# A change to a kernel

A Trainium2 kernel in Tile. Each change is traced through the code before it is run; then its result is given, and at the end why.

## The inputs

From the reference program:

~~~python
D_MODEL = 2048
BATCH = 1
SEQ = 512
DEPTH = 1
HEAD_DIM = 128
N_HEADS = D_MODEL // HEAD_DIM
N_HEADS_A = N_HEADS // 2
N_HEADS_B = N_HEADS - N_HEADS_A
WIDTH_A = N_HEADS_A * HEAD_DIM
WIDTH_B = N_HEADS_B * HEAD_DIM
DIL_CONFIGS = ((128, 1), (512, 4), (2048, 16))
DIL_BLOCK = 128
NSA_KV_GROUPS = 2
NSA_HPG = N_HEADS_B // NSA_KV_GROUPS
KV_WIDTH_B = NSA_KV_GROUPS * HEAD_DIM
CMP_BLOCK = 32
CMP_STRIDE = 16
CMP_HIDDEN = 2 * HEAD_DIM
SEL_BLOCK = 64
SEL_TOP_N = 16
SEL_FORCED_LOCAL = 2
SEL_Q_CHUNK = 64
FORCE_BONUS = 1.0e3
WIN_SIZE = 512
WIN_BLOCK = 128
N_GATES = 3
FFN_HIDDEN = -(-(8 * D_MODEL) // (3 * 256)) * 256
RMS_EPS = 1e-6
NEG_INF = -1e30
COL_SIZES = (WIDTH_A, WIDTH_A, WIDTH_A,
             WIDTH_B,
             KV_WIDTH_B, KV_WIDTH_B,
             KV_WIDTH_B, KV_WIDTH_B,
             KV_WIDTH_B, KV_WIDTH_B,
             N_HEADS_B * N_GATES)
P_IN = sum(COL_SIZES)
kernel_name = "hybrid_dilated_nsa_swiglu_block"
def setup_inputs(seed: int = 0) -> dict:
    key = jax.random.key(seed)
    ks = jax.random.split(key, 20)
    f32 = jnp.float32
    nrm = lambda k, shape, fan_in: jax.random.normal(k, shape, f32) * (fan_in ** -0.5)
    gain = lambda k, shape: 1.0 + 0.02 * jax.random.normal(k, shape, f32)
    return {
        "x": jax.random.normal(ks[0], (BATCH, SEQ, D_MODEL), f32),
        "norm1_g": gain(ks[1], (DEPTH, D_MODEL)),
        "w_in": nrm(ks[2], (DEPTH, D_MODEL, P_IN), D_MODEL),
        "cmp_pe_k": 0.1 * jax.random.normal(ks[3], (DEPTH, CMP_BLOCK, HEAD_DIM), f32),
        "cmp_w1_k": nrm(ks[4], (DEPTH, CMP_BLOCK * HEAD_DIM, CMP_HIDDEN), CMP_BLOCK * HEAD_DIM),
        "cmp_w2_k": nrm(ks[5], (DEPTH, CMP_HIDDEN, HEAD_DIM), CMP_HIDDEN),
        "cmp_pe_v": 0.1 * jax.random.normal(ks[6], (DEPTH, CMP_BLOCK, HEAD_DIM), f32),
        "cmp_w1_v": nrm(ks[7], (DEPTH, CMP_BLOCK * HEAD_DIM, CMP_HIDDEN), CMP_BLOCK * HEAD_DIM),
        "cmp_w2_v": nrm(ks[8], (DEPTH, CMP_HIDDEN, HEAD_DIM), CMP_HIDDEN),
        "grp_norm_a": gain(ks[9], (DEPTH, WIDTH_A)),
        "grp_norm_b": gain(ks[10], (DEPTH, WIDTH_B)),
        "w_out": nrm(ks[11], (DEPTH, WIDTH_A + WIDTH_B, D_MODEL), WIDTH_A + WIDTH_B),
        "norm2_g": gain(ks[12], (DEPTH, D_MODEL)),
        "w_gate": nrm(ks[13], (DEPTH, D_MODEL, FFN_HIDDEN), D_MODEL),
        "w_up": nrm(ks[14], (DEPTH, D_MODEL, FFN_HIDDEN), D_MODEL),
        "w_down": nrm(ks[15], (DEPTH, FFN_HIDDEN, D_MODEL), FFN_HIDDEN),
        "final_g": gain(ks[16], (D_MODEL,)),
    }
def setup_inputs(seed=0):
    import zlib
    import numpy as np
    out = dict(_drawn_inputs(seed))
    spreads = {}
    factors = {'norm1_g': 2.71,
     'cmp_pe_k': 8.0,
     'grp_norm_a': 15.389,
     'grp_norm_b': 15.802,
     'norm2_g': 5.2,
     'final_g': 8.433,
     'cmp_pe_v': 3.109}
    for name, (base, spread) in spreads.items():
        noise = np.random.default_rng([zlib.crc32(name.encode()), seed]).standard_normal(out[name].shape)
        drawn = base * np.exp(spread * noise) if base else spread * noise
        out[name] = __import__('jax').numpy.asarray(drawn.astype(out[name].dtype))
    for name, factor in factors.items():
        out[name] = (out[name] * factor).astype(out[name].dtype)
    return out
~~~

## The kernel

This version passes the check below. Parts that the changes do not touch are left out, as marked.

~~~python
import math
from collections import deque
from contextlib import ExitStack
import numpy as np
import concourse.bass as bass
import concourse.tile as tile
from concourse import mybir
from concourse._compat import with_exitstack
F32 = mybir.dt.float32
F32R = mybir.dt.float32r
AF = mybir.ActivationFunctionType
OP = mybir.AluOpType
S = 512
D = 2048
KB = D // 128
HD = 128
NH = 8
FF = 5632
FB = FF // 128
PH = 4
NPH = FB // PH
PASS2 = tuple(8 * b + a for a in range(8) for b in range(2))
EPS = 1e-6
BIG = 1e30
CLOSE = (1, 2, 3, 4)
OFF_QA, OFF_KA, OFF_VA, OFF_QB = 0, 1024, 2048, 3072
OFF_KC, OFF_VC, OFF_KS, OFF_VS, OFF_KW, OFF_VW, OFF_G = 4096, 4352, 4608, 4864, 5120, 5376, 5632
SM_G1, SM_G2, SM_GF, SM_GA, SM_GB, SM_PK, SM_PV = 0, 16, 32, 48, 56, 64, 96
NSM = 128
NCMP = 31
W1_AFTER = {"ks": (0, 0), "kw": (3, 3), "vs": (3, 3), "vw": (2, 2)}
def plan():
    p = [("c", u) for u in range(8)]
    n = 0
# ... lines 35 to 48 left out
    for half in (1, 0):
        p += [("out", nb, half) for nb in (range(KB) if half else PASS2)]
    p += [("quad", f, q) for f in range(FB) for q in range(4)]
    return p
IN_OFF = {"ks": OFF_KS, "kw": OFF_KW, "vs": OFF_VS, "vw": OFF_VW, "qb": OFF_QB, "qa": OFF_QA,
          "ka": OFF_KA, "va": OFF_VA}
@with_exitstack
def block_kernel(ctx: ExitStack, tc: tile.TileContext, xt, wst, wdn, smalls, wg, w2c, bias, ident_in, out):
    nc = tc.nc
    ctx.enter_context(tc.manual_schedule())
    units = plan()
    pe, act, dve, pool_e, sp = nc.tensor, nc.scalar, nc.vector, nc.gpsimd, nc.sync
    base = ctx.enter_context(tc.tile_pool(name="base", bufs=1))
    wp = ctx.enter_context(tc.tile_pool(name="wp", bufs=1))
    ps = ctx.enter_context(tc.tile_pool(name="ps", bufs=1, space=bass.MemoryType.PSUM))
    sm = base.tile([128, NSM], F32, name="sm")
    ident = base.tile([128, 128], F32, name="ident")
    ones = base.tile([128, 128], F32, name="ones")
    ah = base.tile([128, KB, S], F32R, name="ah")
    al = base.tile([128, KB, S], F32R, name="al")
    dve.memset(ones, 1.0)
    raws = {}
    state = {"dma": 0, "split": 0}
    LA = 4
    def load_to(n):
        while state["dma"] < min(n, len(units)):
            u = state["dma"]
            t = wp.tile([128, 1024], F32, tag="raw", name="raw", bufs=LA)
            sp.dma_start(t, wst[u])
            raws[u] = t
            state["dma"] += 1
    late = {}
    jobs = []
    todo_b = deque()
    lag = deque()
    def wsplit():
        h = wp.tile([128, 512], F32R, tag="wh", name="wh", bufs=5)
        l = wp.tile([128, 512], F32R, tag="wl", name="wl", bufs=5)
        return h, l
    class Job:
        def __init__(self, src, prep=None, post=None, load=None, dst=None):
            self.src, self.prep, self.post, self.load, self.dst = src, prep, post, load, dst
        def first(self):
            if self.load:
                self.load()
            if self.prep:
                self.prep()
            self.h, self.l = self.dst() if self.dst else wsplit()
            act.activation(self.h, self.src(), AF.Copy)
        def second(self):
            dve.tensor_tensor(self.l, self.src(), self.h.bitcast(F32), op=OP.subtract)
            if self.post:
                self.post()
    def half_of(u, k):
        return lambda: raws[u][:, 512 * k:512 * k + 512]
    for u, d in enumerate(units):
        if d[0] != "quad":
            for k in range(2):
                jobs.append(Job(half_of(u, k), load=lambda u=u: load_to(u + 1)))
    n_plain = len(jobs)
    total = n_plain + 14 * FB + KB * NPH
    def split_to(n):
        while state["split"] < min(n + 1, len(jobs)):
            i = state["split"]
            jobs[i].first()
            if i:
                jobs[i - 1].second()
            state["split"] += 1
            if state["split"] == total:
                jobs[i].second()
    def mm3(o, wh, wl, mh, ml, start, stop):
        pe.matmul(o, wh, mh, start=start, stop=False)
        pe.matmul(o, wh, ml, start=False, stop=False)
        pe.matmul(o, wl, mh, start=False, stop=stop)
    pos = {"half": 0}
    side_hook = [lambda: None]
    def next_half():
        i = pos["half"]
        pos["half"] += 1
        split_to(i + (3 if i < len(jobs) - KB - 1 else 4))
        if i < n_plain:
            load_to(i // 2 + LA)
        while lag and lag[0][0] <= i:
            lag.popleft()[1]()
        j = jobs[i]
        return j.h, j.l
    def later(n, f):
        i = len(lag)
        while i and lag[i - 1][0] > pos["half"] + n:
            i -= 1
        lag.insert(i, (pos["half"] + n, f))
    def flush():
        while lag:
            lag.popleft()[1]()
    def run_unit(subs):
        for k in range(2):
            h, l = next_half()
            for s in range(4):
                o, mh, ml, st, sp_ = subs[4 * k + s]
                mm3(o, h[:, 128 * s:128 * s + 128], l[:, 128 * s:128 * s + 128], mh, ml, st, sp_)
                if s % 2:
                    side_hook[0]()
    class Rsqrt:
        def __init__(self, cols, width, eps=None):
            nt = len(cols)
            p = ps.tile([128, 512], F32, tag="misc", name="prs")
            for t, accs in enumerate(cols):
                for i, acc in enumerate(accs):
                    pe.matmul(p[:, 32 * t:32 * t + 32], acc, ones[:, :32], start=(i == 0), stop=(i == len(accs) - 1))
            rs = base.tile([128, 3, 8], F32, tag="rs", name="rs", bufs=2)
            self.v, self.y, self.z = v, y, z = rs[:, 0, :nt], rs[:, 1, :nt], rs[:, 2, :nt]
            if eps is None:
                dve.tensor_scalar(v, p[:, :32 * nt:32], 1.0 / width, EPS, op0=OP.mult, op1=OP.add)
            else:
                dve.scalar_tensor_tensor(v, p[:, :32 * nt:32], 1.0 / width, eps, op0=OP.mult, op1=OP.add)
            act.activation(y, v, AF.Sqrt)
            dve.reciprocal(y, y)
            dve.scalar_tensor_tensor(z, y, -0.5, v, op0=OP.mult, op1=OP.mult)
            dve.tensor_tensor(z, z, y, op=OP.mult)
            dve.scalar_tensor_tensor(y, z, 1.5, y, op0=OP.add, op1=OP.mult)
        def invert(self):
            dve.tensor_tensor(self.z, self.v, self.y, op=OP.mult)
            dve.tensor_scalar(self.v, self.v, EPS, None, op0=OP.mult)
    class Spread:
        def __init__(self, col):
            self.n = col.shape[-1]
            self.r = base.tile([128, 512], F32, tag="r", name="r", bufs=1)
            for t in range(self.n):
                dve.tensor_scalar(self.r[:, 128 * t:128 * t + 128], ident, col[:, t:t + 1], None, op0=OP.mult)
        def __call__(self, copy=True, tag="misc", bufs=1):
            pb = ps.tile([128, 512], F32, tag=tag, name="prb", bufs=bufs)
            for t in range(self.n):
                c = slice(128 * t, 128 * t + 128)
                pe.matmul(pb[:, c], ones, self.r[:, c], start=True, stop=True)
            if not copy:
                return pb
            act.activation(self.r[:, :128 * self.n], pb[:, :128 * self.n], AF.Copy)
            return self.r
    def tokens(*accs):
        return [[a[:, 128 * t:128 * t + 128] for a in accs] for t in range(accs[0].shape[-1] // 128)]
    def split_act(i, src, gain):
        act.activation(ah[:, i, :], src, AF.Copy, scale=gain)
        dve.scalar_tensor_tensor(al[:, i, :], src, gain, ah[:, i, :].bitcast(F32), op0=OP.mult,
                                 op1=OP.subtract)
    attn = ExitStack()
    ap_ = attn.enter_context(tc.tile_pool(name="attn", bufs=1))
    osb = ap_.tile([128, KB, S], F32, name="osb")
    gates = ap_.tile([128, 4, 24], F32, name="gates")
    kc = ap_.tile([128, 160], F32, name="kc")
    acc = ap_.tile([128, 2, S], F32, name="acc")
    dve.memset(kc, 0.0)
    cmp_ = ExitStack()
    cp = cmp_.enter_context(tc.tile_pool(name="cmp", bufs=1))
    kvs = cp.tile([128, 2, 2, 16, 2, 2, 32], F32R, name="kvs")
    wgt = cp.tile([128, KB, 24], F32, name="wgt")
    wgs = cp.tile([128, KB, 2, 24], F32R, name="wgs")
    w2 = osb[:, 0, :].rearrange("p (a b) -> p a b", a=4)
    hids = osb[:, 1, :].rearrange("p (s h) -> p s h", s=2)
    hidt = osb[:, 2, :256].rearrange("p (s a b) -> p s a b", s=2, a=2)
    def tmp(name="tmp"):
        return ap_.tile([128, S], F32, tag="tmp", name=name, bufs=3)
    sp.dma_start(sm, smalls)
    xc = {}
    def load_x(k):
        t = tmp("xc")
        sp.dma_start(t, xt[k])
        xc[k] = t
    load_x(0)
    load_to(1)
    load_x(1)
    sp.dma_start(wgt, wg)
    sp.dma_start(ident, ident_in)
    sp.dma_start(w2, w2c)
    pc = [ps.tile([128, 512], F32, tag=t, name="pc", bufs=2) for t in ("proj", "proj", "sc", "sc")]
    def x_chunk(k):
        x = xc.pop(k)
        g = sm[:, SM_G1 + k:SM_G1 + k + 1]
        split_act(k, x, g)
        if k == 0:
            act.activation(acc[:, 0, :], x, AF.Square)
        else:
            t = tmp("xsq")
            act.activation(t, x, AF.Square)
            dve.tensor_tensor(acc[:, 0, :], acc[:, 0, :], t, op=OP.add)
    for u in range(8):
        for k in (2 * u, 2 * u + 1):
            x_chunk(k)
            if k + 2 < KB:
                load_x(k + 2)
        run_unit([(pc[n], ah[:, 2 * u + k, :], al[:, 2 * u + k, :], u == 0 and k == 0, u == 7 and k == 1)
                  for k in range(2) for n in range(4)])
    act.activation(wgs[:, :, 0, :], wgt, AF.Copy)
    dve.tensor_tensor(wgs[:, :, 1, :], wgt, wgs[:, :, 0, :].bitcast(F32), op=OP.subtract)
    split_to(pos["half"] + 4)
    r1 = Rsqrt(tokens(acc[:, 0, :]), D)
    pg = ps.tile([128, 512], F32, tag="o", name="pg")
    for k in range(KB):
        pe.matmul(pg[:48, :], wgs[:, k, :, :], ah[:, k, :], start=(k == 0), stop=False, skip_group_check=True)
        pe.matmul(pg[:24, :], wgs[:, k, 0, :], al[:, k, :], start=False, stop=(k == KB - 1), skip_group_check=True)
        if k == 11:
            r1 = Spread(r1.y)()
    tasks = deque()
    pend = []
    def kv_low():
        if pend:
            l, u, h = pend.pop()
            dve.tensor_tensor(l, u, h.bitcast(F32), op=OP.subtract)
    def kv_part(s, g, v):
        if not v:
            kv_src[0] = tmp()
            dve.tensor_tensor(kv_src[0], pc[2 * s + g], r1, op=OP.mult)
        tv = kv_src[0].rearrange("p (c i) -> p i c", i=16)
        c = (SM_PK, SM_PV)[s] + 16 * v
        u = cp.tile([128, S], F32, tag="ku", name="ku", bufs=2)
        uv = u.rearrange("p (i c) -> p i c", i=16)
        n = 32 - v
        if v:
            pool_e.memset(uv[:, :, 31:], 0.0)
        dve.tensor_tensor(uv[:, :, :n], tv[:, :, v:], sm[:, c:c + 16, None].to_broadcast([128, 16, n]), op=OP.add)
        h, l = (kvs[:, s, v, :, i, g, :] for i in range(2))
        act.activation(h, uv, AF.Copy)
        kv_low()
        pend.append((l, uv, h))
    kv_src = [None]
    for s in range(2):
        for g in range(2):
            for v in range(2):
                tasks.append(lambda s=s, g=g, v=v: kv_part(s, g, v))
    def task():
        (tasks.popleft() if tasks else kv_low)()
    side_hook[0] = task
    def gates_out():
        t = tmp()
        dve.tensor_tensor(t[:48, :], pg[:48, :], r1[:48, :], op=OP.mult)
        p = ps.tile([128, 4, 128], F32, tag="misc", name="pgt")
        for b in range(4):
            pe.transpose(p[:, b, :48], t[:48, 128 * b:128 * b + 128], ident[:48, :48])
        act.activation(gates, p[:, :, :24], AF.Copy)
        dve.tensor_tensor(gates, gates, p[:, :, 24:48], op=OP.add)
        act.activation(gates, gates, AF.Sigmoid)
    hid = {}
    def w1_unit(n):
        s, i = divmod(n, 8)
        if n == 0:
            hid[0] = ps.tile([128, 512], F32, tag="t", name="phid", bufs=2)
            hid[1] = ps.tile([128, 512], F32, tag="t", name="phid", bufs=2)
        p = hid[s]
        for k in range(2):
            h, l = next_half()
            for a in range(2):
                q = 4 * i + 2 * k + a
                v, r = divmod(q, 16)
                wh, wl = h[:, 256 * a:256 * a + 256], l[:, 256 * a:256 * a + 256]
                pe.matmul(p[:, :256], kvs[:, s, v, r, :, :, :], wh, start=(q == 0), stop=False, skip_group_check=True)
                pe.matmul(p[:64, :256], kvs[:, s, v, r, 0, :, :], wl, start=False, stop=(q == 31),
                          skip_group_check=True)
        if i == 7:
            act.activation(hids[:, s, :], p[:, :256], AF.Copy)
    def compressed(s):
        pt = ps.tile([128, 512], F32, tag="misc", name="phidt")
        for hb in range(2):
            for i in range(2):
                pe.matmul(pt[:, 64 * hb:64 * hb + 64], hids[:, s, 128 * hb:128 * hb + 128],
                          ident[:, 64 * i:64 * i + 64], start=(i == 0), stop=(i == 1))
        h = hidt[:, s, :, :]
        act.activation(h, pt[:, :128].rearrange("p (a b) -> p a b", a=2), AF.Silu)
        yield
        p2 = ps.tile([128, 512], F32, tag="misc", name="pcmp")
        if s == 0:
            for hb in range(2):
                pe.matmul(p2[:, :64], w2[:, hb, :], h[:, hb, :], start=(hb == 0), stop=(hb == 1))
            dve.tensor_copy(kc[:, :64], p2[:, :64])
        else:
            for g in range(2):
                for hb in range(2):
                    pe.matmul(p2[:NCMP, 128 * g:128 * g + 128], h[:, hb, 32 * g:32 * g + NCMP],
                              w2[:, 2 + hb, :], start=(hb == 0), stop=(hb == 1))
                act.activation(et_h[:NCMP, 7 + 3 * g, :], p2[:NCMP, 128 * g:128 * g + 128], AF.Copy)
                dve.tensor_tensor(et_l[:NCMP, 7 + 3 * g, :], p2[:NCMP, 128 * g:128 * g + 128],
                                  et_h[:NCMP, 7 + 3 * g, :].bitcast(F32), op=OP.subtract)
    comp = [compressed(0), compressed(1)]
    def in_unit(p, half):
        run_unit([(p, ah[:, 8 * half + k, :], al[:, 8 * half + k, :], half == 0 and k == 0,
                   half == 1 and k == 7) for k in range(8)])
    def kvq(tag):
        return ap_ if tag[1] in "sw" else late["pool"]
    def evac(p, tag, scale=None, keep=False):
        t = tmp()
        if scale is None:
            dve.tensor_tensor(t, p, r1, op=OP.mult)
        else:
            dve.scalar_tensor_tensor(t, p, scale, r1, op0=OP.mult, op1=OP.mult)
        h = kvq(tag).tile([128, S], F32R, tag=tag + "h", name=tag + "h")
        l = kvq(tag).tile([128, S], F32R, tag=tag + "l", name=tag + "l")
        act.activation(h, t, AF.Copy)
        dve.tensor_tensor(l, t, h.bitcast(F32), op=OP.subtract)
        return (h, l, t) if keep else (h, l)
    def evac_v(p):
        t = tmp()
        dve.tensor_tensor(t, p, r1, op=OP.mult)
        return t
    def v_turn(t, tag):
        p = ps.tile([128, 512], F32, tag="misc", name="pv")
        for b in range(4):
            pe.transpose(p[:, 128 * b:128 * b + 128], t[:, 128 * b:128 * b + 128], ident)
        h = kvq(tag).tile([128, S], F32R, tag=tag + "h", name=tag + "h")
        l = kvq(tag).tile([128, S], F32R, tag=tag + "l", name=tag + "l")
        act.activation(h, p, AF.Copy)
        dve.tensor_tensor(l, p, h.bitcast(F32), op=OP.subtract)
        return (h, l)
    SCALE = -1.0 / math.sqrt(HD)
    def load_bias(i):
        b = late["pool"].tile([128, 640], F32, tag="bias", name="bias", bufs=2)
        sp.dma_start(b, bias[i])
        return b
    class Att:
        def __init__(self, kind, q, k, v, bias_t, gate, o, first, last, done=None):
            self.kind, self.q, self.k, self.v, self.bias = kind, q, k, v, bias_t
            self.gate, self.o, self.first, self.last, self.done = gate, o, first, last, done
            self.e = {}
            self.s_steps = [self.cmp_s] if kind == "cmp" else [lambda: self.s([3]), lambda: self.s([2]),
                                                               lambda: self.s([1, 0])]
            self.t_steps = [self.cmp_t, self.cmp_pv] if kind == "cmp" else [
                lambda: self.t([3]), lambda: self.t([2]), lambda: self.t([1, 0]), self.pv]
        def scale_rows(self, e, den, t, guard):
            if guard:
                dve.tensor_scalar(den, den, 1e-30, None, op0=OP.max)
            dve.reciprocal(den, den)
            if self.gate is None:
                dve.tensor_scalar(e, e, den, None, op0=OP.mult)
            else:
                dve.tensor_scalar(e, e, den, gates[:, t, self.gate:self.gate + 1], op0=OP.mult, op1=OP.mult)
        def s(self, tiles):
            p = ps.tile([128, 512], F32, tag="sc", name="psc", bufs=2)
            e = late["pool"].tile([128, 128 * sum(t + 1 for t in tiles)], F32, tag=f"e{tiles[0]}", name="e")
            st = late["pool"].tile([128, 4], F32, tag="st", name="st", bufs=4)
# ... lines 385 to 394 left out
            for c, t in enumerate(tiles):
                n = 128 * (t + 1)
                et = e[:, oe:oe + n]
                m, den = st[:, 2 * c:2 * c + 1], st[:, 2 * c + 1:2 * c + 2]
                dve.tensor_tensor_reduce(et, p[:, o:o + n], self.bias[:, 384 - 128 * t:512], 1.0, 3e38,
                                         OP.add, OP.min, m)
                act.activation(et, et, AF.Exp, bias=m, scale=-1.0, accum_out=den)
                self.scale_rows(et, den, t, self.kind == "win")
# ... lines 403 to 405 left out
        def t(self, tiles):
            p = ps.tile([128, 512], F32, tag="t", name="pt", bufs=2)
            o = 0
            for t in tiles:
                for b in range(t + 1):
                    pe.transpose(p[:, 128 * (o + b):128 * (o + b) + 128], self.e[t][:, 128 * b:128 * b + 128],
                                 ident)
                o += t + 1
            o = 0
            for t in tiles:
                src = p[:, 128 * o:128 * (o + t + 1)].rearrange("p (b q) -> p b q", q=128)
                hi = et_h[:, t:t + 3 * t + 1:3, :]
                lo = et_l[:, t:t + 3 * t + 1:3, :]
                act.activation(hi, src, AF.Copy)
                dve.tensor_tensor(lo, src, hi.bitcast(F32), op=OP.subtract)
                o += t + 1
        def pv(self):
            vh, vl = self.v()
            if self.first:
                self.o["p"] = ps.tile([128, 512], F32, tag="o", name="po")
            p = self.o["p"]
            for b in range(4):
                q0 = min(b, 2)
                n = 4 - q0
                mh = et_h[:, 3 * b + q0:3 * b + 4, :]
                ml = et_l[:, 3 * b + q0:3 * b + 4, :]
                mm3(p[:, 128 * q0:512], vh[:, 128 * b:128 * b + 128], vl[:, 128 * b:128 * b + 128], mh, ml,
                    self.first and b == 0, self.last and b == 3)
            if self.last:
                self.done(p)
        def cmp_s(self):
            p = ps.tile([128, 512], F32, tag="sc", name="psc", bufs=2)
            e = late["pool"].tile([128, 4, 32], F32, tag="ec", name="ec")
            st = late["pool"].tile([128, 8], F32, tag="stc", name="stc", bufs=2)
            q = self.q[2]
            for t in range(4):
                pe.matmul(p[:, 32 * t:32 * t + 32], q[:, 128 * t:128 * t + 128], self.k, start=True, stop=True)
            for t in range(4):
                dve.tensor_tensor_reduce(e[:, t, :NCMP], p[:, 32 * t:32 * t + NCMP],
                                         self.bias[:, 512 + 32 * t:512 + 32 * t + NCMP], 1.0, 1e29, OP.add,
                                         OP.min, st[:, t:t + 1])
                act.activation(e[:, t, :NCMP], e[:, t, :NCMP], AF.Exp, bias=st[:, t:t + 1], scale=-1.0,
                               accum_out=st[:, 4 + t:5 + t])
            dve.tensor_scalar(st[:, 4:8], st[:, 4:8], 1e-30, None, op0=OP.max)
            dve.reciprocal(st[:, 4:8], st[:, 4:8])
            for t in range(4):
                dve.tensor_scalar(e[:, t, :NCMP], e[:, t, :NCMP], st[:, 4 + t:5 + t],
                                  gates[:, t, self.gate:self.gate + 1], op0=OP.mult, op1=OP.mult)
            self.ec = e
        def cmp_t(self):
            p = ps.tile([128, 512], F32, tag="t", name="pt", bufs=2)
            for t in range(4):
                pe.transpose(p[:NCMP, 128 * t:128 * t + 128], self.ec[:, t, :NCMP], ident)
            src = p[:NCMP, :].rearrange("p (b q) -> p b q", q=128)
            act.activation(et_h[:NCMP, 0:4, :], src, AF.Copy)
            dve.tensor_tensor(et_l[:NCMP, 0:4, :], src, et_h[:NCMP, 0:4, :].bitcast(F32), op=OP.subtract)
        def cmp_pv(self):
            vh, vl = self.v()
            self.o["p"] = ps.tile([128, 512], F32, tag="o", name="po")
            mm3(self.o["p"], vh, vl, et_h[:NCMP, 0:4, :], et_l[:NCMP, 0:4, :], True, False)
    queue = deque()
    now = [0]
    cur = {"s": None, "t": None, "ready": deque(), "turn": 0}
    SLACK = 2
    def step():
        now[0] += 1
        for _ in range(2):
            turn = cur["turn"]
            cur["turn"] ^= 1
            if turn == 0:
                if cur["t"] is None and cur["ready"] and cur["ready"][0][0] + SLACK < now[0]:
                    cur["t"] = cur["ready"].popleft()[1]
                    cur["ti"] = 0
                    cur["tat"] = -9
                a = cur["t"]
                if a is not None:
                    is_pv = cur["ti"] == len(a.t_steps) - 1
                    if is_pv and (cur["tat"] + SLACK > now[0] or (a.v is not None and not a.v.ready())):
                        continue
                    a.t_steps[cur["ti"]]()
                    cur["tat"] = now[0]
                    cur["ti"] += 1
                    if cur["ti"] == len(a.t_steps):
                        cur["t"] = None
                    return True
            else:
                if cur["s"] is None and queue and len(cur["ready"]) == 0:
                    if isinstance(queue[0], Att):
                        cur["s"] = queue.popleft()
                        cur["si"] = 0
                    else:
                        queue.popleft()()
                        return True
                a = cur["s"]
                if a is not None:
                    t = cur["t"]
                    if t is not None and t.kind != "cmp" and a.kind != "cmp" and cur["ti"] <= cur["si"]:
                        continue
                    a.s_steps[cur["si"]]()
                    cur["si"] += 1
                    if cur["si"] == len(a.s_steps):
                        cur["s"] = None
                        cur["ready"].append((now[0], a))
                    return True
        return False
    def idle():
        return not queue and cur["s"] is None and cur["t"] is None and not cur["ready"]
    class V:
        def __init__(self, x=None):
            self.x = x
        def ready(self):
            return self.x is not None
        def __call__(self):
            return self.x
    first_acc = {0: True, 1: True}
    def head_done(i, grp):
        def f(p):
            act.activation(osb[:, i, :], p, AF.Copy)
            a = acc[:, grp, :]
            if first_acc[grp]:
                act.activation(a, p, AF.Square)
                first_acc[grp] = False
            else:
                t = tmp("osq")
                act.activation(t, p, AF.Square)
                pool_e.tensor_tensor(a, a, t, op=OP.add)
        return f
    def proj_block(upto=None):
        return ps.tile([128, 512], F32, tag="proj", name="pp", bufs=2)
    kv = {}
    n1 = 0
    def kv_group(g, w1):
        nonlocal n1
        for name in ("ks", "kw", "vs", "vw"):
            p = proj_block()
            for half in range(2):
                in_unit(p, half)
                if w1:
                    if name == "ks" and half == 0:
                        gates_out()
                    if W1_AFTER[name][half]:
# ... lines 547 to 555 left out
            else:
                kv[name] = V()
                t = evac_v(p)
                queue.append(lambda t=t, name=name, v=kv[name]: setattr(v, "x", v_turn(t, name)))
    kv_group(0, True)
    cmp_.close()
    late["pool"] = attn.enter_context(tc.tile_pool(name="attn2", bufs=1))
    et_h = late["pool"].tile([128, 13, 128], F32R, name="et_h")
    et_l = late["pool"].tile([128, 13, 128], F32R, name="et_l")
    dve.memset(et_h[:, 11, :].bitcast(F32), 0.0)
    dve.memset(et_l[:, 11, :].bitcast(F32), 0.0)
    for _ in range(2):
        queue.appendleft(lambda: next(comp[1], None))
    side_hook[0] = step
    for j in range(NH):
        if j == 4:
            kv_group(1, False)
        g = j // 4
        bb = load_bias(8 + j)
        ba = load_bias(j)
        p = proj_block()
        for half in range(2):
            in_unit(p, half)
        q = evac(p, "qb", SCALE, True)
        o = {}
        queue.append(Att("cmp", q, kc[:, 32 * g:32 * g + 32],
                         V((et_h[:NCMP, 7 + 3 * g, :], et_l[:NCMP, 7 + 3 * g, :])), bb, 3 * j, o, True, False))
        queue.append(Att("sel", q, kv["ks"], kv["vs"], bb, 3 * j + 1, o, False, False))
        queue.append(Att("win", q, kv["kw"], kv["vw"], bb, 3 * j + 2, o, False, True, head_done(8 + j, 1)))
        p = proj_block()
        for half in range(2):
            in_unit(p, half)
        q = evac(p, "qa", SCALE)
        p = proj_block()
        for half in range(2):
            in_unit(p, half)
        k = evac(p, "ka")
        v = V()
        queue.append(Att("dil", q, k, v, ba, None, {}, True, True, head_done(j, 0)))
        p = proj_block()
        for half in range(2):
            in_unit(p, half)
            if j == NH - 1 and half == 0:
                for i in range(8):
                    later(i // 2, lambda i=i: split_act(i, osb[:, 8 + i, :], sm[:, SM_GB + i:SM_GB + i + 1]))
        t = evac_v(p)
        queue.append(lambda t=t, v=v: setattr(v, "x", v_turn(t, "va")))
    base_u = units.index(("quad", 0, 0))
    dn_loads = deque((p, nb) for p in range(NPH - 1) for nb in range(KB))
    dn = {}
    def load_dn():
        if dn_loads:
            k = dn_loads.popleft()
            dn[k] = wp.tile([128, 512], F32, tag="rawd", name="rawd", bufs=2)
            sp.dma_start(dn[k], wdn[k[0], k[1]])
    fin = []
    def load_fin(n):
        while len(fin) < min(n, KB // 2):
            k = 2 * len(fin)
            fin.append(wp.tile([128, 1024], F32, tag="raw", name="fin", bufs=LA))
            sp.dma_start(fin[-1].rearrange("p (n c) -> p n c", n=2), wdn[NPH - 1, k:k + 2].rearrange("n p c -> p n c"))
    def quad_jobs(f, order):
        u = base_u + 4 * f
        def q(i, k):
            return raws[u + i][:, 512 * k:512 * k + 512]
        def comb(o, a, b, op):
            return lambda: dve.tensor_tensor(o(), a(), b(), op=op)
        def nxt(i):
            return lambda: load_to(u + 4 + i + 1)
        r = {}
        for k in range(2):
            A11, A21, A22, A12 = (lambda i=i, k=k: q(i, k) for i in range(4))
            if f == 0:
                def s1(A11=A11, A21=A21, A22=A22):
                    comb(A11, A11, A21, OP.subtract)()
                    comb(A21, A21, A22, OP.add)()
# ... lines 632 to 657 left out
    ORDER = ("P1", "P7", "P4", "P6", "P5", "P2", "P3")
    def dn_job(p, nb):
        return Job(lambda: dn[p, nb], post=load_dn)
    def kept(nb):
        def f():
            n = nb % 4
            if nb < 8:
                return ah[:, nb, :], al[:, nb, :]
            t = term["B11" if nb < 12 else "T1"]
            return tuple(a[:, 2 * n:2 * n + 2, :].rearrange("p a b -> p (a b)") for a in t)
        return f
# ... lines 669 to 683 left out
        jobs.append(Job(lambda nb=nb: fin[nb // 2][:, 512 * (nb % 2):512 * (nb % 2) + 512], dst=kept(nb),
                        post=(lambda nb=nb: load_fin(nb // 2 + LA + 1)) if nb % 2 else None))
    load_dn()
    load_dn()
    def out_unit(half, tag="proj"):
        p = ps.tile([128, 512], F32, tag=tag, name="pab", bufs=2)
        c = 8 - 8 * half
        run_unit([(p, ah[:, c + k, :], al[:, c + k, :], k == 0, k == 7) for k in range(8)])
        return p
    rest = {}
    def close_attention():
        side_hook[0] = lambda: None
        def norms():
            r = rest["r"] = Rsqrt(tokens(acc[:, 0, :]) + tokens(acc[:, 1, :]), NH * HD)
            r.invert()
        def turn_a():
            rest["a"] = Spread(rest["r"].z[:, :4])
        def turn_q():
            r = rest["r"]
            rest["a"] = rest["a"](False, "o")
            dve.tensor_tensor(r.z[:, 4:], r.y[:, 4:], r.z[:, :4], op=OP.mult)
            rest["q"] = Spread(r.z[:, 4:])
        def close():
            rest["q"] = rest["q"]()
            attn.close()
            ffn = rest["ffn"] = ctx.enter_context(tc.tile_pool(name="ffn", bufs=1))
            for name in ("B11", "T1", "B21", "T4"):
                term[name] = tuple(ffn.tile([128, 8, 256], F32R, name=name + x) for x in "hl")
            rest["hs"] = ffn.tile([128, KB, S], F32, name="hs")
            for nb in range(KB):
                sp.dma_start(rest["hs"][:, nb, :], xt[nb])
            for nb, p in pab:
                later(nb // 2, lambda nb=nb, p=p: add_b(nb, p))
# ... lines 717 to 720 left out
    def last_steps():
        step()
        if idle():
            close_attention()
    def add_b(nb, p):
        h = rest["hs"][:, nb, :]
        dve.tensor_tensor(h, h, rest["a"], op=OP.mult)
        dve.tensor_tensor(p, p, rest["q"], op=OP.mult)
        dve.tensor_tensor(h, h, p, op=OP.add)
# ... lines 730 to 743 left out
    def ft(name="ft"):
        return ffn.tile([128, S], F32, tag="ft", name=name, bufs=2)
    sacc = ft("sacc")
    LO, HI = slice(0, 256), slice(256, 512)
    def gain2(nb):
        return sm[:, SM_G2 + nb:SM_G2 + nb + 1]
    def high(name, n, src, gain=1.0):
        act.activation(term[name][0][:, n, :], src, AF.Copy, scale=gain)
    def low(name, n, src, gain=None):
        h, l = (a[:, n, :] for a in term[name])
        if gain is None:
            dve.tensor_tensor(l, src, h.bitcast(F32), op=OP.subtract)
        else:
            dve.scalar_tensor_tensor(l, src, gain, h.bitcast(F32), op0=OP.mult, op1=OP.subtract)
    def terms(nb):
        h, k, n = hs[:, nb, :], hs[:, nb % 8, :], nb % 8
        g, gk = gain2(nb), gain2(nb % 8)
        sq = ps.tile([128, S], F32, tag="sc", name="sq", bufs=2)
        t = ps.tile([128, S], F32, tag="t", name="tm", bufs=2)
        def stt(o, a, b, op):
            dve.scalar_tensor_tensor(o, a, b, t[:, LO] if op != OP.bypass else t[:, HI], op0=OP.mult, op1=op)
        def sums():
            if nb:
                dve.tensor_tensor(sacc, sacc, sq, op=OP.add)
        def squares():
            act.activation(sq if nb else sacc, h, AF.Square)
        if nb < 8:
            def s1():
                dve.tensor_tensor(t[:, LO], h[:, HI], h[:, LO], op=OP.subtract)
                squares()
                high("B11", n, h[:, LO], g)
                high("T1", n, t[:, LO], g)
            def s2():
                sums()
                low("B11", n, h[:, LO], g)
                low("T1", n, t[:, LO], g)
            return [s1, s2]
        def s1():
            squares()
            act.activation(t[:, LO], k[:, HI], AF.Copy, scale=gk)
            high("B21", n, h[:, LO], g)
        def s2():
            dve.scalar_tensor_tensor(t[:, LO], h[:, HI], g, t[:, LO], op0=OP.mult, op1=OP.subtract)
            sums()
            low("B21", n, h[:, LO], g)
            high("T3", n, t[:, LO])
        def s3():
            dve.scalar_tensor_tensor(t[:, HI], k[:, LO], gk, t[:, LO], op0=OP.mult, op1=OP.add)
            low("T3", n, t[:, LO])
            high("T2", n, t[:, HI])
        def s4():
            dve.scalar_tensor_tensor(t[:, LO], h[:, LO], g, t[:, HI], op0=OP.mult, op1=OP.subtract)
            low("T2", n, t[:, HI])
            high("T4", n, t[:, LO])
        def s5():
            low("T4", n, t[:, LO])
# ... lines 800 to 803 left out
        later(0, lambda nb=nb, p=p: dve.tensor_tensor(hs[:, nb, :], hs[:, nb, :], p, op=OP.add))
# ... lines 805 to 809 left out
    OPERAND = {"P1": "B11", "P2": "B21", "P3": "B22", "P4": "T4", "P5": "T1", "P6": "T2", "P7": "T3"}
    banks = {n: ps.tile([128, 512], F32, tag=t, name=n, bufs=2)
             for n, t in (("P1", "proj"), ("P7", "proj"), ("P4", "sc"), ("P6", "sc"), ("P3", "t"))}
    banks["P5"] = ps.tile([128, 512], F32, tag="o", name="P5")
    dbanks = {}
    st = {}
    def product(f, name):
        key = {"P2": "P1", "P3": "P5" if f else "P3"}.get(name, name)
        if key == name:
            st[key] = banks[name]
        p = st[key][:, :256]
        th, tl = term[OPERAND[name]]
        for k in range(2):
            h, l = next_half()
            for s in range(4):
                mm(p, h[:, 128 * s:128 * s + 128], l[:, 128 * s:128 * s + 128], th[:, 4 * k + s, :],
                   tl[:, 4 * k + s, :], key == name and k == 0 and s == 0, k == 1 and s == 3)
    def mm(o, wh, wl, mh, ml, start, stop):
        pe.matmul(o, wh, mh, start=start, stop=False, skip_group_check=True)
        pe.matmul(o, wh, ml, start=False, stop=False, skip_group_check=True)
        pe.matmul(o, wl, mh, start=False, stop=stop, skip_group_check=True)
    def finish(f, g, u, c):
        g, u = g[:, c], u[:, c]
        h, l = ah[:, 12 + f % PH, c], al[:, 12 + f % PH, c]
        act.activation(g, g, AF.Silu)
        def up():
            dve.tensor_tensor(u, u, g, op=OP.mult)
            act.activation(h, u, AF.Copy)
        n = 0 if c == LO else 1
        later(n, up)
        later(n + 1, lambda: dve.tensor_tensor(l, u, h.bitcast(F32), op=OP.subtract))
    def after(f, name):
        def x(k):
            return st[k][:, :256]
        def add(o, a, b):
            dve.tensor_tensor(o, a, b, op=OP.add)
        g, u = st.get("g"), st.get("u")
# ... lines 847 to 869 left out
    def down(ph, nb):
        n = nb % (3 if ph else 2)
        if n not in dbanks:
            dbanks[n] = banks["P3"] if not n else (ps.tile([128, 512], F32, tag="t", name="pd", bufs=2) if n == 1 else
                                                ps.tile([128, 512], F32, tag="misc", name="pd"))
        p = dbanks[n]
        h, l = next_half()
        for i in range(PH):
            mm3(p, h[:, 128 * i:128 * i + 128], l[:, 128 * i:128 * i + 128], ah[:, 12 + i, :], al[:, 12 + i, :],
                i == 0, i == PH - 1)
        def add():
            if not ph:
                dve.tensor_tensor(hs[:, nb, :], hs[:, nb, :], st["inv"], op=OP.mult)
            dve.tensor_tensor(hs[:, nb, :], hs[:, nb, :], p, op=OP.add)
# ... lines 884 to 903 left out
    def last():
# ... lines 905 to 910 left out
        def scaled(r, nb, n, th):
            h = hs[:, nb:nb + n, (LO, HI)[th]]
            dve.tensor_tensor(h, h, r[:, None, :256].to_broadcast([128, n, 256]), op=OP.mult)
            sp.dma_start(out[th, :, nb:nb + n, :], h)
        def square(nb, th):
            c = (LO, HI)[th]
            h = hs[:, nb, c]
            if nb == 0:
                act.activation(sacc[:, c], h, AF.Square)
            else:
                t = sqt[:, (LO, HI)[nb % 2]]
                act.activation(t, h, AF.Square)
                if nb < KB - 1:
                    (dve if nb > 12 else pool_e).tensor_tensor(sacc[:, c], sacc[:, c], t, op=OP.add)
            act.activation(h, h, AF.Copy, scale=sm[:, SM_GF + nb:SM_GF + nb + 1])
        r = None
        for th in range(2):
            c = (LO, HI)[th]
            for nb in range(KB):
                p = ps.tile([128, 512], F32, tag=("proj", "sc", "t")[nb % 3], name="pl", bufs=2)
# ... lines 931 to 960 left out
    ident = np.eye(128, dtype=np.float32)
# ... lines 962 to 964 left out
    mult = ((r <= 128).astype(np.float64) + (r % 4 == 0) + (r % 16 == 0)) * (r >= 0)
# ... lines 966 to 982 left out
    wst = np.empty((len(units), 128, 1024), np.float32)
    def cols(w, c, half):
        return w[1024 * half:1024 * half + 1024, c:c + 128].reshape(8, 128, 128).transpose(1, 0, 2)
# ... lines 986 to 997 left out
        wst[i] = b.reshape(128, 1024)
    wdn = np.ascontiguousarray(w_down.reshape(NPH, PH, 128, KB, 128).transpose(0, 3, 2, 1, 4))
    wdn = wdn.reshape(NPH, KB, 128, 512)
    sm = np.zeros((128, NSM), np.float32)
# ... lines 1002 to 1006 left out
    wg = np.ascontiguousarray(w_in[:, OFF_G:OFF_G + 24].reshape(16, 128, 24).transpose(1, 0, 2))
    w2 = np.stack([np.asarray(a[k])[0].reshape(2, 128, 128) for k in ("cmp_w2_k", "cmp_w2_v")])
    w2 = np.ascontiguousarray(w2.reshape(4, 128, 128).transpose(1, 0, 2))
    ident, bias = _constants()
    return {"xt": xt, "wst": wst, "wdn": wdn, "smalls": sm, "wg": wg, "w2c": w2, "bias": bias, "ident_in": ident}
_OUT = (2, 128, KB, 256)
def kernel(**inputs):
# ... lines 1014 to 1018 left out
    for name, a in laid.items():
        arrays[f"in_{name}_dram"] = a
        args.append(nc.dram_tensor(f"in_{name}_dram", a.shape, mybir.dt.from_np(a.dtype),
                                   kind="ExternalInput").ap())
    args.append(nc.dram_tensor("out_0_dram", _OUT, F32, kind="ExternalOutput").ap())
# ... lines 1024 to 1030 left out
~~~

## The check

Each version is built for the chip and then run in the instruction-level simulator with its race detector on. The run must end, and the outputs must be finite and agree with the reference within bounds. A version can fail by a data race, a semaphore race, a deadlock, NaN or inf, wrong values, a read of memory that it has not written, or a refusal by the build. The simulator fills memory that was never written with NaN and refuses most reads of bytes that still belong to an earlier tile. Tile gives a tile its slot at its first write; tiles of one tag take their slots in the order in which the code first writes them, while other ready work may be reordered; a deadlock over slots is found when the kernel is built. The race detector takes semaphore waits and drains, with what follows from them, as order. Queue order serves between TensorE's matmuls and transposes, except in the row-tile case below; on another engine it does not order a compute instruction's write after an earlier compute instruction's read, whatever the distance. It also counts as data races, when nothing orders them, two engines on one PSUM bank and 32-partition quadrant, reads included; two matmuls from different row tiles of one tiling mode into one bank and quadrant; and two Pool instructions in which different Q7 cores both read or both write the same 16 partitions, the cores being counted from each operand's start partition. A wait on an engine's compute instruction covers its earlier compute instructions. Most reads of SBUF or PSUM bytes last written under another tensor's name are refused, padding included.

## Change 1, to the kernel above

~~~diff
--- before.py
+++ after.py
@@ -22,6 +22,8 @@
 PASS2 = tuple(8 * b + a for a in range(8) for b in range(2))
 EPS = 1e-6
 BIG = 1e30
+TWO = 1
+AHEAD = (1,2)
 CLOSE = (1, 2, 3, 4)
 OFF_QA, OFF_KA, OFF_VA, OFF_QB = 0, 1024, 2048, 3072
 OFF_KC, OFF_VC, OFF_KS, OFF_VS, OFF_KW, OFF_VW, OFF_G = 4096, 4352, 4608, 4864, 5120, 5376, 5632
@@ -67,6 +69,10 @@
     ah = base.tile([128, KB, S], F32R, name="ah")
     al = base.tile([128, KB, S], F32R, name="al")
     dve.memset(ones, 1.0)
+    act.activation(ident[:, :1], ones[:, :1], AF.Copy)
+    warm = ps.tile([128, 512], F32, tag="misc", name="warm")
+    for _ in range(10):
+        pe.matmul(warm[:, :128], ones, ones, start=True, stop=True)
     raws = {}
     state = {"dma": 0, "split": 0}
     LA = 4
@@ -74,7 +80,9 @@
         while state["dma"] < min(n, len(units)):
             u = state["dma"]
             t = wp.tile([128, 1024], F32, tag="raw", name="raw", bufs=LA)
-            sp.dma_start(t, wst[u])
+            for k in range(2 if u < TWO else 1):
+                c = slice(512 * k, 512 * k + 512) if u < TWO else slice(0, 1024)
+                sp.dma_start(t[:, c], wst[u][:, c])
             raws[u] = t
             state["dma"] += 1
     late = {}
@@ -125,7 +133,7 @@
     def next_half():
         i = pos["half"]
         pos["half"] += 1
-        split_to(i + (3 if i < len(jobs) - KB - 1 else 4))
+        split_to(i + (AHEAD[i] if i < len(AHEAD) else 3 if i < len(jobs) - KB - 1 else 4))
         if i < n_plain:
             load_to(i // 2 + LA)
         while lag and lag[0][0] <= i:
@@ -141,10 +149,10 @@
         while lag:
             lag.popleft()[1]()
     def run_unit(subs):
-        for k in range(2):
+        for k in range(0, len(subs), 4):
             h, l = next_half()
             for s in range(4):
-                o, mh, ml, st, sp_ = subs[4 * k + s]
+                o, mh, ml, st, sp_ = subs[k + s]
                 mm3(o, h[:, 128 * s:128 * s + 128], l[:, 128 * s:128 * s + 128], mh, ml, st, sp_)
                 if s % 2:
                     side_hook[0]()
@@ -204,7 +212,8 @@
     wgs = cp.tile([128, KB, 2, 24], F32R, name="wgs")
     w2 = osb[:, 0, :].rearrange("p (a b) -> p a b", a=4)
     hids = osb[:, 1, :].rearrange("p (s h) -> p s h", s=2)
-    hidt = osb[:, 2, :256].rearrange("p (s a b) -> p s a b", s=2, a=2)
+    hidt = [osb[:, 2, :128].rearrange("p (a r b) -> p a r b", a=2, r=1),
+            osb[:, 3, :384].rearrange("p (a g r b) -> p a g r b", a=2, g=2, r=3)]
     def tmp(name="tmp"):
         return ap_.tile([128, S], F32, tag="tmp", name=name, bufs=3)
     sp.dma_start(sm, smalls)
@@ -216,27 +225,24 @@
     load_x(0)
     load_to(1)
     load_x(1)
-    sp.dma_start(wgt, wg)
-    sp.dma_start(ident, ident_in)
-    sp.dma_start(w2, w2c)
     pc = [ps.tile([128, 512], F32, tag=t, name="pc", bufs=2) for t in ("proj", "proj", "sc", "sc")]
-    def x_chunk(k):
+    def square(k, x):
+        t = acc[:, 0, :] if k == 0 else cp.tile([128, S], F32, tag="ku", name="xsq", bufs=2)
+        act.activation(t, x, AF.Square)
+        if k:
+            dve.tensor_tensor(acc[:, 0, :], acc[:, 0, :], t, op=OP.add)
+    for k in range(KB):
         x = xc.pop(k)
-        g = sm[:, SM_G1 + k:SM_G1 + k + 1]
-        split_act(k, x, g)
-        if k == 0:
-            act.activation(acc[:, 0, :], x, AF.Square)
-        else:
-            t = tmp("xsq")
-            act.activation(t, x, AF.Square)
-            dve.tensor_tensor(acc[:, 0, :], acc[:, 0, :], t, op=OP.add)
-    for u in range(8):
-        for k in (2 * u, 2 * u + 1):
-            x_chunk(k)
-            if k + 2 < KB:
-                load_x(k + 2)
-        run_unit([(pc[n], ah[:, 2 * u + k, :], al[:, 2 * u + k, :], u == 0 and k == 0, u == 7 and k == 1)
-                  for k in range(2) for n in range(4)])
+        split_act(k, x, sm[:, SM_G1 + k:SM_G1 + k + 1])
+        later(0 if k < KB - 1 else -1, lambda k=k, x=x: square(k, x))
+        if k + 2 < KB:
+            load_x(k + 2)
+        if k == 4:
+            sp.dma_start(wgt, wg)
+            sp.dma_start(ident, ident_in)
+            sp.dma_start(w2, w2c)
+        run_unit([(pc[n], ah[:, k, :], al[:, k, :], k == 0, k == KB - 1) for n in range(4)])
+    flush()
     act.activation(wgs[:, :, 0, :], wgt, AF.Copy)
     dve.tensor_tensor(wgs[:, :, 1, :], wgt, wgs[:, :, 0, :].bitcast(F32), op=OP.subtract)
     split_to(pos["half"] + 4)
@@ -310,22 +316,29 @@
             for i in range(2):
                 pe.matmul(pt[:, 64 * hb:64 * hb + 64], hids[:, s, 128 * hb:128 * hb + 128],
                           ident[:, 64 * i:64 * i + 64], start=(i == 0), stop=(i == 1))
-        h = hidt[:, s, :, :]
-        act.activation(h, pt[:, :128].rearrange("p (a b) -> p a b", a=2), AF.Silu)
+        h = hidt[s]
+        for hb in range(2):
+            c = slice(64 * hb, 64 * hb + 64)
+            if s == 0:
+                act.activation(h[:, hb, 0, :], pt[:, c], AF.Silu)
+            else:
+                for g in range(2):
+                    c = slice(64 * hb + 32 * g, 64 * hb + 32 * g + 32)
+                    act.activation(h[:, hb, g, :, :], pt[:, None, c].to_broadcast([128, 3, 32]), AF.Silu)
         yield
         p2 = ps.tile([128, 512], F32, tag="misc", name="pcmp")
         if s == 0:
             for hb in range(2):
-                pe.matmul(p2[:, :64], w2[:, hb, :], h[:, hb, :], start=(hb == 0), stop=(hb == 1))
+                pe.matmul(p2[:, :64], w2[:, hb, :], h[:, hb, 0, :], start=(hb == 0), stop=(hb == 1))
             dve.tensor_copy(kc[:, :64], p2[:, :64])
         else:
             for g in range(2):
                 for hb in range(2):
-                    pe.matmul(p2[:NCMP, 128 * g:128 * g + 128], h[:, hb, 32 * g:32 * g + NCMP],
+                    pe.matmul(p2[:96, 128 * g:128 * g + 128], h[:, hb, g, :, :],
                               w2[:, 2 + hb, :], start=(hb == 0), stop=(hb == 1))
-                act.activation(et_h[:NCMP, 7 + 3 * g, :], p2[:NCMP, 128 * g:128 * g + 128], AF.Copy)
-                dve.tensor_tensor(et_l[:NCMP, 7 + 3 * g, :], p2[:NCMP, 128 * g:128 * g + 128],
-                                  et_h[:NCMP, 7 + 3 * g, :].bitcast(F32), op=OP.subtract)
+                v = et_h[:, 7 + 3 * g, :]
+                act.activation(v[:96], p2[:96, 128 * g:128 * g + 128], AF.Copy)
+                dve.tensor_tensor(v[32:64], p2[32:64, 128 * g:128 * g + 128], v[32:64].bitcast(F32), op=OP.subtract)
     comp = [compressed(0), compressed(1)]
     def in_unit(p, half):
         run_unit([(p, ah[:, 8 * half + k, :], al[:, 8 * half + k, :], half == 0 and k == 0,
@@ -436,6 +449,7 @@
         def cmp_s(self):
             p = ps.tile([128, 512], F32, tag="sc", name="psc", bufs=2)
             e = late["pool"].tile([128, 4, 32], F32, tag="ec", name="ec")
+            e3 = late["e3"]
             st = late["pool"].tile([128, 8], F32, tag="stc", name="stc", bufs=2)
             q = self.q[2]
             for t in range(4):
@@ -449,20 +463,19 @@
             dve.tensor_scalar(st[:, 4:8], st[:, 4:8], 1e-30, None, op0=OP.max)
             dve.reciprocal(st[:, 4:8], st[:, 4:8])
             for t in range(4):
-                dve.tensor_scalar(e[:, t, :NCMP], e[:, t, :NCMP], st[:, 4 + t:5 + t],
-                                  gates[:, t, self.gate:self.gate + 1], op0=OP.mult, op1=OP.mult)
-            self.ec = e
+                dve.tensor_scalar(e3[:, t, :, :NCMP], e[:, t, None, :NCMP].to_broadcast([128, 3, NCMP]),
+                                  st[:, 4 + t:5 + t], gates[:, t, self.gate:self.gate + 1],
+                                  op0=OP.mult, op1=OP.mult)
         def cmp_t(self):
             p = ps.tile([128, 512], F32, tag="t", name="pt", bufs=2)
             for t in range(4):
-                pe.transpose(p[:NCMP, 128 * t:128 * t + 128], self.ec[:, t, :NCMP], ident)
-            src = p[:NCMP, :].rearrange("p (b q) -> p b q", q=128)
-            act.activation(et_h[:NCMP, 0:4, :], src, AF.Copy)
-            dve.tensor_tensor(et_l[:NCMP, 0:4, :], src, et_h[:NCMP, 0:4, :].bitcast(F32), op=OP.subtract)
+                pe.transpose(p[:96, 128 * t:128 * t + 128], late["e3"][:, t, :, :], ident)
+            src = p.rearrange("p (b q) -> p b q", q=128)
+            act.activation(et_h[:96, 0:4, :], src[:96], AF.Copy)
+            dve.tensor_tensor(et_h[64:96, 0:4, :], src[64:96], et_h[64:96, 0:4, :].bitcast(F32), op=OP.subtract)
         def cmp_pv(self):
-            vh, vl = self.v()
             self.o["p"] = ps.tile([128, 512], F32, tag="o", name="po")
-            mm3(self.o["p"], vh, vl, et_h[:NCMP, 0:4, :], et_l[:NCMP, 0:4, :], True, False)
+            pe.matmul(self.o["p"], self.v(), et_h[:96, 0:4, :], start=True, stop=False)
     queue = deque()
     now = [0]
     cur = {"s": None, "t": None, "ready": deque(), "turn": 0}
@@ -562,6 +575,8 @@
     late["pool"] = attn.enter_context(tc.tile_pool(name="attn2", bufs=1))
     et_h = late["pool"].tile([128, 13, 128], F32R, name="et_h")
     et_l = late["pool"].tile([128, 13, 128], F32R, name="et_l")
+    late["e3"] = late["pool"].tile([128, 4, 3, 32], F32, name="e3")
+    dve.memset(late["e3"], 0.0)
     dve.memset(et_h[:, 11, :].bitcast(F32), 0.0)
     dve.memset(et_l[:, 11, :].bitcast(F32), 0.0)
     for _ in range(2):
@@ -579,7 +594,7 @@
         q = evac(p, "qb", SCALE, True)
         o = {}
         queue.append(Att("cmp", q, kc[:, 32 * g:32 * g + 32],
-                         V((et_h[:NCMP, 7 + 3 * g, :], et_l[:NCMP, 7 + 3 * g, :])), bb, 3 * j, o, True, False))
+                         V(et_h[:96, 7 + 3 * g, :]), bb, 3 * j, o, True, False))
         queue.append(Att("sel", q, kv["ks"], kv["vs"], bb, 3 * j + 1, o, False, False))
         queue.append(Att("win", q, kv["kw"], kv["vw"], bb, 3 * j + 2, o, False, True, head_done(8 + j, 1)))
         p = proj_block()
~~~

### Trace

1. Hunks, in order.
- Constants `TWO = 1`, `AHEAD = (1,2)`.
- ScalarE write of `ident[:, :1]`; PSUM tile `warm` (tag `misc`), ten matmuls.
- `load_to`: unit 0 arrives as two half DMAs (tag `raw`).
- `next_half`: lookahead 1 and 2 for halves 0 and 1.
- `run_unit`: one half per four subs.
- `hidt`: `osb[:, 2, :128]` and `osb[:, 3, :384]`.
- x loop: one chunk per half; deferred `square` into tag `ku`; `wgt`, `ident`, `w2` DMAs move to `k == 4`; `flush()`.
- `compressed`: Silu output tripled for s = 1; `p2[:96]`; `et_h` columns 7 and 10 on 96 partitions.
- `cmp_s`, `cmp_t`, `cmp_pv`: tile `late["e3"]`, 96-row transposes, one matmul.
- New tile `name="e3"` in pool `attn2`, with a memset; `V(et_h[:96, ...])`.

2. Warm-up. `ones` is memset on the line before both new readers. Column 0 of `ident` is overwritten by the DMA at `k == 4`, a write after write on one tile that Tile orders. The first reader of `ident` is `Spread`, after the loop; `wgt` is first read after `flush()`, and `w2` in `compressed`. PSUM holds proj 2, sc 2, t 2, misc 1, o 1 = 8 banks. `warm` reuses `misc` and is released after its tenth matmul, before `prs` is written.

3. Lookahead. Is job i complete when its matmuls are traced? At i = 0, `split_to(1)` runs `first` of jobs 0 and 1 and `second` of job 0. At i = 1, `split_to(3)` reaches `second` of job 2. At i = 2, `split_to(5)` is the old rule, with jobs 2 to 5 live in 5 `wh` slots. The DMA halves `0:512` and `512:1024` match `half_of(u, k)`. With eight subs, `k` takes 0 and 4, the old indices. The x loop uses 16 halves, as 8 × 2 did, with `start` at k = 0 and `stop` at k = 15.

4. Tag `tmp`, 3 slots. On trip k, `pos["half"]` is k, so `later(0, ...)` has key k and fires inside that trip's `next_half` (`lag[0][0] <= i`).
- Trip 0: x0, x1 and x2 fill three slots; `square(0)` is the last reader of x0.
- Trip 1: `load_x(3)` takes x0's slot, whose readers are all traced already.
- Trip 8: x10 takes x7's slot in the same way.
- Trip 15: key 14 ≤ 15, no load.

`xsq` has left `tmp`, so three slots are enough. In `ku` it has the shape and `bufs` of `u`, and each tile is read by the add on the next line.

5. `compressed`. `osb[:, 3, :]` is next written by `head_done(3, 0)`, long after the two `comp[1]` steps at the head of `queue`. Where `comp[0]` runs is left out in `kv_group`. Column 31 of each group now reaches the matmul. Is it written and finite? `pt[:, 64*hb:64*hb+64]` is fully written, and `pool_e.memset(uv[:, :, 31:], 0.0)` covers the missing input, so row 31 of `p2` is finite. The stationary operand is [128, 3 × 32], giving M = 96, which matches `p2[:96]`. Afterwards `v` holds hi, lo, hi on partitions 0–31, 32–63, 64–95. The subtract has one PSUM input, starts at partition 32 on every operand, and waits for the ScalarE copy through `v`.

6. The packed product. `cmp_t` leaves hi, hi, lo in `et_h[:96, 0:4, :]`. A K = 96 matmul gives vh·eh + vl·eh + vh·el, the three terms of `mm3`. Column 31 of `e3` stays zero from the memset, so rows 31, 63 and 95 add zero times a finite value. `Att.t` writes columns 3, 6, 9, 12; 2, 5, 8; 1, 4; 0, so columns 7 and 10 survive. This matmul and the following `pv` matmuls all start at row 0, so no two row tiles meet in bank `o`. One `cmp_s` per head, with sel, win and dil between, keeps each `cmp_t` ahead of the next write to `e3`. The arithmetic holds.

7. SBUF bytes per partition during attention, from the printed tiles.
- base: 1536 + 65536 + 192 + 2048 = 69312.
- wp: 16384 + 20480 + 4096 = 40960.
- attn: 32768 + 384 + 640 + 4096 + 6144 + 16384 = 60416.
- attn2: 13312 + 5120 + 16384 + (2048 + 1536 + 1536) + 128 + 512 + 64 = 40640.

The sum is 211328. A separate 1536-byte slot would give 212864, against about 212992 (the Trainium skill, "SBUF — State Buffer", gives roughly 208 KiB usable per partition). It would fit narrowly; whether a separate slot exists is the next question.

8. Tag of the new tile. It is made by `late["pool"].tile([128, 4, 3, 32], F32, name="e3")`, with no `tag` and no `bufs`. An untagged tile takes its name as tag, and `attn2` has `bufs=1`. Does that tag already exist in this pool? `Att.s` allocates `late["pool"].tile(..., tag=f"e{tiles[0]}", name="e")`, and `s_steps` begins with `self.s([3])`, so its tag is `"e3"`. Both share one slot of 2048 bytes, so the space in step 7 does not grow.

9. Lifetimes in that slot.
- `dve.memset(late["e3"], 0.0)` is the first write of the tag and takes the slot before the head loop.
- The same tile is written by `cmp_s` and read by `cmp_t` for heads 0 to 7. It is released only after the transposes of head 7.
- Head 0: `cmp_s` runs. Then sel's `s([3])` makes its first write, `dve.tensor_tensor_reduce(et, p[:, o:o + n], ...)`, into a new tile of tag `e3`, which waits for that release.

Can head 7's `cmp_t` be reached without it, even with reordering? It needs head 7's `cmp_s`, which needs a `psc` tile of tag `sc` (2 slots, first written in code order). The `psc` of sel's `s([3])` for head 0 is held until the blocked reduce reads it. The `psc` of win's `s([3])` is held likewise, since its `e` has the same tag. Both `sc` slots are then stuck, and head 1's `cmp_s` never gets one. The cycle is closed: the reduce waits for slot `e3`, slot `e3` waits for `cmp_t` of head 7, and that waits for `sc`, which waits for the reduce. Lines 385 to 394 of `s` are left out; the allocation and the reduce are printed.

10. Weighing. Steps 2 to 7 close without a fault: slots, banks, written bytes and the packed product agree with the code. The tag collision in steps 8 and 9 is a cycle over slots on every schedule, and such a cycle is found when the kernel is built, before any run. It rests on the name serving as the default tag. If the tile had its own slot, the next risk would be the 128-byte margin of step 7, and beyond that a pass. The forecast is a deadlock on slot `e3`, reported at build.

Verdict before the run: it deadlocks (chance of passing: 10 in 100).

### Result

The version deadlocked.

~~~text
DeadlockException: Deadlock detected!
Tile raw_1537 (needed by I-1538, InstDMACopy from kernel.py::85) is waiting for a slot of tag 'raw' (without tag= or offset=, a tile's tag is its name) of pool 'wp' (bufs=4); all of that tag's slots are held by raw_1302, raw_1343, raw_1405, raw_1485.
Tile e_1414 (needed by I-1419, InstCustomDveAnt from kernel.py::412) is waiting for a slot of tag 'e3' of pool 'attn2' (bufs=1); all of that tag's slots are held by e3_1219.
Tile psc_1457 (needed by I-1460, InstMatmult from kernel.py::128) is waiting for a slot of tag 'sc' of pool 'ps' (bufs=2); all of that tag's slots are held by psc_1413, psc_1441.
If the tiles on a line above must be live at the same time, raise bufs= for their tag or give some of them another tag.
  line 1039, in kernel: with tile.TileContext(nc) as tc:
~~~

## Trying a fix

Steps 8 and 9 found this. e_1414, needed at line 412, waits for tag 'e3' of attn2, held by e3_1219; psc_1413 and psc_1441 hold 'sc', so psc_1457 waits, and the raw line follows. The persistent tile needs a tag that Att.s never forms.

~~~diff
--- before.py
+++ after.py
@@ -576,5 +576,5 @@
     et_h = late["pool"].tile([128, 13, 128], F32R, name="et_h")
     et_l = late["pool"].tile([128, 13, 128], F32R, name="et_l")
-    late["e3"] = late["pool"].tile([128, 4, 3, 32], F32, name="e3")
+    late["e3"] = late["pool"].tile([128, 4, 3, 32], F32, tag="ec3", name="ec3")
     dve.memset(late["e3"], 0.0)
     dve.memset(et_h[:, 11, :].bitcast(F32), 0.0)
~~~

Tag 'ec3' has one tile and one slot, so the score tiles of tag 'e3' again wait only for their own transposes. The new slot costs 1536 bytes and brings the attention total to 212864 of about 212992. An allocation outside the printed tiles could exceed that 128-byte margin, and the packed product has not yet run. The arithmetic and written rows close, so a pass is more likely. Chance of passing: 73 in 100.

The patched version was refused by the build.

~~~text
ValueError: Not enough space for pool "attn2" with 41.1875 kb per partition, max_allocated=0 in MemoryType.SB. There was 41.15625 kb per partition left
  Pool allocated at kernel.py:575
  line 1040, in kernel: block_kernel(tc, *args)
~~~

### A second try, on top of the first

The first fault is gone from this message, but the patch fell short on space: the build now refuses pool attn2 before any schedule is checked. The message asks 41.1875 kb, which is 42176 bytes, step 7's 40640 plus the new 1536. It reports 41.15625 kb left, 42144 bytes, so 32 bytes are missing and step 7's 128-byte margin did not exist. The separate ec3 slot must stay, so this pool, or one opened before it and still open, has to give up at least 32 bytes. Slots of tags 'st' and 'stc' take 32 bytes each in that sum. The four bufs of 'st' and two of 'stc' hold short-lived statistics whose printed readers end within s or cmp_s. Dropping one of each leaves every operand and the packed product as they are and frees 64 bytes.

~~~diff
--- before.py
+++ after.py
@@ -395,5 +395,5 @@
             p = ps.tile([128, 512], F32, tag="sc", name="psc", bufs=2)
             e = late["pool"].tile([128, 128 * sum(t + 1 for t in tiles)], F32, tag=f"e{tiles[0]}", name="e")
-            st = late["pool"].tile([128, 4], F32, tag="st", name="st", bufs=4)
+            st = late["pool"].tile([128, 4], F32, tag="st", name="st", bufs=3)
             o = 0
             qh, ql = self.q[:2]
@@ -451,5 +451,5 @@
             e = late["pool"].tile([128, 4, 32], F32, tag="ec", name="ec")
             e3 = late["e3"]
-            st = late["pool"].tile([128, 8], F32, tag="stc", name="stc", bufs=2)
+            st = late["pool"].tile([128, 8], F32, tag="stc", name="stc", bufs=1)
             q = self.q[2]
             for t in range(4):
~~~

The pool falls to 42112 bytes against 42144 left, a margin of 32. With fewer slots a new statistics tile may wait sooner, but only for reads written earlier in the code, so no cycle over slots follows from the printed lines. The schedule and the packed values are still untested beyond this allocation. Both were traced without a fault, which favours a pass. Chance of passing: 86 in 100.

The patched version passed the check.

The run confirms that the tag `ec3` and the two smaller buffer counts together build and pass in the simulator; the patched version was not run on a chip. The patch cures both faults. It gives up one slot each of `st` and `stc`, so a possible overlap of statistics steps, and no part of the packed product. No run tested either count alone. No printed line reads column 7 of `et_l` now.

## Why change 1 failed

The deciding rule for the deadlock is the tag default that the message itself states: a tile without `tag=` or `offset=` takes its name as tag. In the passing kernel the tag `e3` held only short-lived `e` tiles, each released by the transposes of `t([3])`, and `len(cur["ready"]) == 0` kept the next `s([3])` behind them.

The second fault follows another rule: a pool must fit into what the pools before it leave, and only the build's own figure tells how much that is. Step 7 subtracts the printed tiles from about 212992 bytes, which would leave 42304 for `attn2`. The build had 160 bytes less, a share that no printed tile explains. The shared slot had hidden this, because it added nothing to the pool.

On a chip. The build stops while the instructions are being ordered, so no program exists and nothing reaches a chip.

The trace in hindsight. Steps 8 and 9 decided the deadlock, and the cause is the reported one. Step 9 likely misnames the second holder of `sc`: "The `psc` of win's `s([3])` is held likewise". In code order sel's `s([2])` and `s([1, 0])` come next, and `psc_1441` and `psc_1457` follow `psc_1413` by only 28 and 44 ids, so they are likely those two.

The message settles step 10's doubt about the default tag. Step 7 adds its printed tiles correctly, 211328 and 212864, but its "It would fit narrowly" is false: the first try's run was refused for space. Step 10 named that margin as the next risk. Step 5 rested on left-out lines for `comp[0]`, step 9 on those of `s`; both said so. The patched version's pass shows no further fault in either.

To carry over. When a change adds a long-lived tile to a pool, compare its tag, or its name if it has none, with every tag of that pool, expanding formatted tags such as `f"e{tiles[0]}"` for each call. On a match, check whether the holder's last reader depends on a tile that waits for the same slot. Before giving the tile its own slot, count the space again, and do not trust a margin of a few hundred bytes that rests on printed tiles alone.
